# A change to a kernel

A Trainium2 kernel in Tile. Each change is traced through the code before it is run; then its result is given, and at the end why.

## The inputs

From the reference program:

~~~python
D_MODEL = 1024
BATCH = 1
SEQ = 128
DEPTH = 1
DEC_BATCH = 1
DEC_SEQ = 1024
PAST_LEN = 128
GRID_W = 64
N_HEADS = 8
N_KV_HEADS = 2
HEAD_DIM = 128
GROUP = N_HEADS // N_KV_HEADS
ATTN_WIDTH = N_HEADS * HEAD_DIM
KV_WIDTH = N_KV_HEADS * HEAD_DIM
POOL_WINDOWS = (2, 4, 8, 16)
N_POOL_GROUPS = 4
POOL_GROUP_DIM = 128
POOL_WIDTH = N_POOL_GROUPS * POOL_GROUP_DIM
IN_WIDTH = ATTN_WIDTH + 2 * KV_WIDTH + POOL_WIDTH + 2 * D_MODEL
SPLITS = (ATTN_WIDTH, ATTN_WIDTH + KV_WIDTH, ATTN_WIDTH + 2 * KV_WIDTH,
          ATTN_WIDTH + 2 * KV_WIDTH + POOL_WIDTH, ATTN_WIDTH + 2 * KV_WIDTH + POOL_WIDTH + D_MODEL)
D_FF = 2816
N_MOD = 9
ROPE_THETA = 10000.0
Q_BLOCK = 128
LN_EPS = 1e-6
RMS_EPS = 1e-6
ALPHA = (2.0 * DEPTH) ** 0.25
BETA = (8.0 * DEPTH) ** -0.25
kernel_name = "hybrid_flow_prefix_gqa_pool_macaron"
_drawn_inputs = setup_inputs
def setup_inputs(seed: int = 0) -> dict:
    key = jax.random.key(seed)
    ks = jax.random.split(key, 24)
    f32 = jnp.float32
    def nrm(k, shape, scale):
        return jax.random.normal(k, shape, f32) * scale
    return {
        'x_prompt': nrm(ks[0], (BATCH, SEQ, D_MODEL), 1.0),
        'x_sample': nrm(ks[1], (DEC_BATCH, DEC_SEQ, D_MODEL), 1.0),
        'cache_k': nrm(ks[2], (DEC_BATCH, DEPTH, PAST_LEN, N_KV_HEADS, HEAD_DIM), 1.0),
        'cache_v': nrm(ks[3], (DEC_BATCH, DEPTH, PAST_LEN, N_KV_HEADS, HEAD_DIM), 1.0),
        'c': nrm(ks[4], (DEC_BATCH, D_MODEL), 1.0),
        'c_ctx': nrm(ks[5], (D_MODEL,), 1.0),
        'w_mod': nrm(ks[6], (DEPTH, D_MODEL, N_MOD * D_MODEL), 0.1 * D_MODEL ** -0.5),
        'b_mod': nrm(ks[7], (DEPTH, N_MOD * D_MODEL), 0.01),
        'ln_g': 1.0 + nrm(ks[8], (DEPTH, 3, D_MODEL), 0.02),
        'ln_b': nrm(ks[9], (DEPTH, 3, D_MODEL), 0.02),
        'ffn1_w1': nrm(ks[10], (DEPTH, D_MODEL, 2 * D_FF), D_MODEL ** -0.5),
        'ffn1_w2': nrm(ks[11], (DEPTH, D_FF, D_MODEL), BETA * D_FF ** -0.5),
        'w_in': nrm(ks[12], (DEPTH, D_MODEL, IN_WIDTH), D_MODEL ** -0.5),
        'q_norm_g': 1.0 + nrm(ks[13], (DEPTH, HEAD_DIM), 0.02),
        'k_norm_g': 1.0 + nrm(ks[14], (DEPTH, HEAD_DIM), 0.02),
        'pool_w': nrm(ks[15], (DEPTH, N_POOL_GROUPS, POOL_GROUP_DIM, POOL_GROUP_DIM), POOL_GROUP_DIM ** -0.5),
        'pool_scale': 1.0 + nrm(ks[16], (DEPTH, POOL_WIDTH), 0.1),
        'w_up_attn': nrm(ks[17], (DEPTH, ATTN_WIDTH, D_MODEL), ATTN_WIDTH ** -0.5),
        'w_up_pool': nrm(ks[18], (DEPTH, POOL_WIDTH, D_MODEL), POOL_WIDTH ** -0.5),
        'w_out': nrm(ks[19], (DEPTH, D_MODEL, D_MODEL), BETA * D_MODEL ** -0.5),
        'ffn2_w1': nrm(ks[20], (DEPTH, D_MODEL, 2 * D_FF), D_MODEL ** -0.5),
        'ffn2_w2': nrm(ks[21], (DEPTH, D_FF, D_MODEL), BETA * D_FF ** -0.5),
    }
def setup_inputs(seed=0):
    import zlib
    import numpy as np
    out = dict(_drawn_inputs(seed))
    spreads = {}
    factors = {'cache_k': 8.0,
     'cache_v': 8.0,
     'c': 3.271,
     'b_mod': 3.966,
     'ffn1_w1': 5.971,
     'ffn1_w2': 5.94,
     'q_norm_g': 8.0,
     'k_norm_g': 8.213,
     'pool_w': 3.765,
     'pool_scale': 8.0,
     'w_up_attn': 8.0,
     'w_up_pool': 3.737,
     'w_out': 3.679,
     'ffn2_w1': 5.874,
     'ffn2_w2': 5.878}
    for name, (base, spread) in spreads.items():
        noise = np.random.default_rng([zlib.crc32(name.encode()), seed]).standard_normal(out[name].shape)
        drawn = base * np.exp(spread * noise) if base else spread * noise
        out[name] = __import__('jax').numpy.asarray(drawn.astype(out[name].dtype))
    for name, factor in factors.items():
        out[name] = (out[name] * factor).astype(out[name].dtype)
    return out
~~~

## The kernel

This version passes the check below. Parts that the changes do not touch are left out, as marked.

~~~python
from collections import deque
from contextlib import ExitStack
from functools import partial
import concourse.bass as bass
import concourse.tile as tile
from concourse import mybir
from concourse._compat import with_exitstack
from concourse.masks import make_identity
F32 = mybir.dt.float32
F32R = mybir.dt.float32r
BF16 = mybir.dt.bfloat16
AF = mybir.ActivationFunctionType
ALU = mybir.AluOpType
AX = mybir.AxisListType
P = 128
D = 1024
KC = 8
NF = 22
G = 3
GT = 384
NT = 1152
HD = 128
ALPHA = 2.0 ** 0.25
EPS = 1e-6
SCALE = float(HD) ** -0.5
WINDOWS = (2, 4, 8, 16)
CTX0 = 8
LAT0 = 8 + 128 + 16
PW = LAT0 + 1024 + 8
LAT, CTX = 0, 1
LAG = 3
DVE_KC = (1, 4, 6)
LATE = 3
ORDER = "SSSTVTVTV"
class Layer:
    def __init__(self, tc, a, ctx):
        self.tc, self.nc, self.a = tc, tc.nc, a
        self.side = deque()
        self.n = 0
        ep = ctx.enter_context
        self.const = ep(tc.tile_pool(name="const", bufs=1))
        self.ph = self.xs = self.hs = None
        self.feed = ep(tc.tile_pool(name="feed", bufs=1))
        self.mods = iter(())
        self.ps = ep(tc.tile_pool(name="ps", bufs=8, space=bass.MemoryType.PSUM))
        self.dram = ep(tc.tile_pool(name="dram", bufs=1, space=bass.MemoryType.DRAM))
    def name(self, s):
        self.n += 1
        return f"{s}_{self.n}"
    def add_side(self, gen):
        self.side.append(gen)
    def tick(self, n=1):
        for _ in range(n):
            while self.side:
                try:
                    next(self.side[0])
                    break
                except StopIteration:
                    self.side.popleft()
            else:
                next(self.mods, None)
    def flush(self):
        while self.side:
            self.tick()
    def bank(self):
        return self.ps.tile([P, 512], F32, tag="w", name=self.name("w"))
    def xslot(self, shape=(P, 2, GT)):
        return self.xs.tile(list(shape), F32R, tag="x", name=self.name("x"), bufs=12)
    def qslot(self):
        return self.hs.tile([P, 2, GT], F32, tag="q", name=self.name("q"), bufs=12)
    def kvslot(self, dt=F32R, shape=(P, 2, GT)):
        return self.hs.tile(list(shape), dt, tag="kv", name=self.name("kv"), bufs=12)
    def t(self, shape, tag, dt=F32, bufs=2, pool=None):
        return (pool or self.ph).tile(list(shape), dt, tag=tag, name=self.name(tag), bufs=bufs)
    def split(self, hi, lo, src):
        self.nc.scalar.activation(hi, src, AF.Copy)
        self.nc.vector.tensor_tensor(lo, src, hi.bitcast(F32), ALU.subtract)
    def load(self, out, src):
        self.last_load = self.nc.sync.dma_start(out, src).ins
    def raw_tile(self):
        return self.feed.tile([P, D], F32, tag="raw", name=self.name("raw"), bufs=5)
    def raw(self, src, n=D):
        r = self.raw_tile()[:, :n]
        self.load(r if len(src.shape) == 2 else r.rearrange("p (a b) -> p a b", a=src.shape[1]), src)
        return r
    def weight(self, src, n=D):
        r = self.raw(src, n)
        hi, lo = self.opnd()[:, :n], self.opnd()[:, :n]
        self.split(hi, lo, r)
        return hi, lo
    def mm3(self, out, lhs, rhs, start, stop):
        (lh, ll), (rh, rl) = lhs, rhs
        mm = partial(self.nc.tensor.matmul, skip_group_check=True)
        mm(out, lhsT=lh, rhs=rh, start=start, stop=False)
        mm(out, lhsT=lh, rhs=rl, start=False, stop=False)
        mm(out, lhsT=ll, rhs=rh, start=False, stop=stop)
    def transpose(self, out, src):
        self.nc.tensor.transpose(out, src, self.ident)
    def rows(self, t):
        return slice(t * P, (t + 1) * P)
    def setup(self):
        nc, a, c = self.nc, self.a, self.const
        self.sil_t = c.tile([P, 2, KC], F32, tag="silt", name="silt")
        nc.gpsimd.dma_start(self.sil_t, a["c_t"])
        ones = c.tile([1, P], F32, tag="ones", name="ones")
        nc.vector.memset(ones, 1.0)
        self.sil = []
        for cond in range(2):
            s = c.tile([P, D], F32, tag=f"sil{cond}", name=f"sil{cond}")
            row = self.raw_tile()
            nc.sync.dma_start(row[:1], a["c_rows"][cond])
            for h in range(2):
                cs = slice(h * 512, (h + 1) * 512)
                b = self.bank()
                nc.tensor.matmul(b, lhsT=ones, rhs=row[:1, cs], start=True, stop=True)
                nc.scalar.activation(s[:, cs], b, AF.Silu)
            self.sil.append(s)
        nc.scalar.activation(self.sil_t, self.sil_t, AF.Silu)
        self.bmod = c.tile([P, 72], F32, tag="bmod", name="bmod")
        nc.gpsimd.dma_start(self.bmod, a["b_mod"])
        self.ident = c.tile([P, P], F32, tag="ident", name="ident")
        make_identity(nc, self.ident)
        self.mhalf = c.tile([P, 16], F32, tag="mhalf", name="mhalf")
        nc.gpsimd.memset(self.mhalf, -0.5)
        self.mod = c.tile([P, 2, 72], F32, tag="mod", name="mod")
        self.modulators = [c.tile([P, 2, 2, KC], F32, tag=f"md{i}", name=f"md{i}") for i in range(3)]
        dd = lambda s, n: self.dram.tile(list(s), F32, tag=n, name=n)
        self.gate_d = [[dd((KC, P), f"gate{i}_{cond}") for cond in range(2)] for i in range(3)]
        self.x1_d = [dd((P, 3, D), f"x1_{g}") for g in range(G)]
        self.x2_d = [dd((P, D), "x2_c"), dd((P, 4, D), "x2_0"), dd((P, 4, D), "x2_1")]
        self.h_d = [[dd((P, 8, 2, 512), f"h{i}_{g}") for g in range(6)] for i in range(2)]
        self.fc_d = [dd((P, D), f"fc{i}") for i in range(2)]
        self.sg_d = [[dd((P, 2 * GT), f"sg_{g}_{d}") for d in range(KC)] for g in range(G)]
    def junk(self):
        if "tmp" in self.pools:
            return self.pools["tmp"].tile([P, D], BF16, tag="tmp", name=self.name("junk"), bufs=6)
        return self.t([P, D], "junk", dt=BF16, bufs=1)
    def mod_block(self, b, src):
        nc = self.nc
        w = self.raw(src)
        for cond in range(2):
            junk = self.junk()
            nc.vector.scalar_tensor_tensor(
                junk, w, 1.0, self.sil[cond], ALU.mult, ALU.mult,
                accum_out=self.mod[:, cond, b : b + 1],
            )
            yield
    def shift_scale(self, i, kind, cond, ks, m):
        b = self.bmod[:, (3 * i + kind) * KC + ks.start : (3 * i + kind) * KC + ks.stop]
        o = self.modulators[i][:, kind, cond, ks]
        if kind == 0:
            self.nc.vector.tensor_tensor(o, m, b, ALU.add)
        else:
            self.nc.vector.scalar_tensor_tensor(o, m, 1.0, b, ALU.add, ALU.add)
    def mod_head(self, kc):
        nc, a = self.nc, self.a
        if kc in DVE_KC:
            for part in range(2):
                col = part * KC + kc
                w = self.raw(a["w_mod_v"][DVE_KC.index(kc), part])
                for cond in range(2):
                    junk = self.junk()
                    m = self.mod[:, cond, col : col + 1]
                    nc.vector.scalar_tensor_tensor(
                        junk, w, 1.0, self.sil[cond], ALU.mult, ALU.mult, accum_out=m
                    )
                    self.shift_scale(0, part, cond, slice(kc, kc + 1), m)
            return
        acc = self.bank()
        unit = a["w_mod_h"][kc - sum(k < kc for k in DVE_KC)]
        for lo in range(0, KC, 4):
            w = self.raw(unit[:, lo : lo + 4].rearrange("p k c -> p (k c)")).rearrange("p (k c) -> p k c", k=4)
            for k in range(4):
                nc.tensor.matmul(
                    acc[:2, :256], lhsT=self.sil_t[:, :, lo + k], rhs=w[:, k, :],
                    start=lo + k == 0, stop=lo + k == KC - 1,
                )
        rows = self.pc()[:2, :256]
        nc.scalar.activation(rows, acc[:2, :256], AF.Copy)
        b = self.bank()
        for part in range(2):
            nc.tensor.transpose(b[:, 2 * part : 2 * part + 2], rows[:, part * P : (part + 1) * P], self.ident[:2, :2])
        for part in range(2):
            for cond in range(2):
                self.shift_scale(0, part, cond, slice(kc, kc + 1), b[:, 2 * part + cond : 2 * part + cond + 1])
    def mod_part(self, part):
        for b in range(part * KC, (part + 1) * KC):
            yield from self.mod_block(b, self.a["w_mod"][b - 2 * KC])
        nc, c = self.nc, self.const
        i, kind = divmod(part, 3)
        cols = slice(part * KC, (part + 1) * KC)
        for cond in range(2):
            m, b = self.mod[:, cond, cols], self.bmod[:, cols]
            if kind < 2:
                self.shift_scale(i, kind, cond, slice(0, KC), m)
            else:
                gt = c.tile([P, KC], F32, tag="gt", name=self.name("gt"), bufs=2)
                nc.vector.tensor_tensor(gt, m, b, ALU.add)
                if i != 1:
                    nc.vector.tensor_scalar(gt, gt, 0.5, None, ALU.mult)
                nc.gpsimd.dma_start(
                    self.gate_d[i][cond].rearrange("k p -> p k"), gt,
                    allow_slow_non_contiguous=True,
                )
        yield
    def modulate(self, slot, src, i, kc, g):
        m = self.raw_tile()[:, :GT]
        if g == 0:
            self.modulated(m[:, :P], src[:, :P], i, CTX, kc)
            self.modulated(m[:, P:], src[:, P:], i, LAT, kc)
        else:
            self.modulated(m, src, i, LAT, kc)
        self.split(slot[:, 0, :], slot[:, 1, :], m)
    def x_from_dram(self, src, i, g, out):
        for q in range(4):
            r = self.raw(src[g][:, :, q * 256 : (q + 1) * 256], 768)
            for k in range(2):
                b = self.bank()
                for t in range(3):
                    self.transpose(b[:, t * P : (t + 1) * P], r[:, t * 256 + k * P : t * 256 + (k + 1) * P])
                s = self.xslot()
                self.modulate(s, b[:, :GT], i, 2 * q + k, g)
                out.append(s)
                yield
    def norm_consts(self, i, pool):
        nc, a = self.nc, self.a
        lg = self.t([P, D], "lg", bufs=1, pool=pool)
        lb = self.t([P, D], "lb", bufs=1, pool=pool)
        with self.tc.issue_after(self.last_load):
            nc.sync.dma_start(lg, a["ln_g"][i].partition_broadcast(P))
            nc.sync.dma_start(lb, a["ln_b"][i].partition_broadcast(P))
        return lg, lb
    def norm_gates(self, i, pool):
        out = []
        for cond in range(2):
            t = self.t([P, D], f"gate{cond}", bufs=1, pool=pool)
            flat = self.gate_d[i][cond].rearrange("k p -> (k p)")
            self.nc.sync.dma_start(t, flat.partition_broadcast(P))
            out.append(t)
        return out
    def residual_norm(self, g, acc, *args):
        for j in range(3):
            yield from self.norm_tile(3 * g + j, (acc[0][j], acc[1][j]), *args)
    def norm_tile(self, t, acc, gates, aff, res_of, dst):
# ... lines 245 to 254 left out
        for h, cs in enumerate(halves):
            nc.vector.tensor_tensor(y[:, cs], acc[h], gate[:, cs], ALU.mult)
        yield
        nc.vector.scalar_tensor_tensor(y, res, ALPHA, y, ALU.mult, ALU.add, accum_out=mu)
        nc.vector.tensor_scalar(mu, mu, -1.0 / D, None, ALU.mult)
        nc.scalar.activation(res, y, AF.Square, bias=mu, accum_out=rs)
        nc.gpsimd.tensor_scalar(rs, rs, 1.0 / D, EPS, ALU.mult, ALU.add)
        nc.gpsimd.tensor_tensor(rs, rs, self.mhalf[:, 0:1], ALU.pow)
        yield
        nc.vector.scalar_tensor_tensor(y, y, mu, lg, ALU.add, ALU.mult)
        yield
        nc.vector.scalar_tensor_tensor(y, y, rs, lb, ALU.mult, ALU.add)
        nc.gpsimd.dma_start(dst(t), y)
        yield
    def open_pools(self, stack, name, tags):
        tile_pool = lambda t: self.tc.tile_pool(name=f"{name}_{t}", bufs=1, reuse_waits="tile")
        self.pools = {t: stack.enter_context(tile_pool(t)) for t in tags}
        self.ph = None
    def opnd(self):
        return self.pools["op"].tile([P, 1024], F32R, tag="op", name=self.name("op"), bufs=self.op_bufs)
    def tsum(self):
        return self.pools["ts"].tile([P, 2, 512], F32, tag="ts", name=self.name("ts"), bufs=2)
    def tmp(self):
        return self.pools["tmp"].tile([P, 512], F32, tag="tmp", name=self.name("tmp"), bufs=6)
    def pc(self, dt=F32):
        return self.pools["pc"].tile([P, 512], dt, tag="pc", name=self.name("pc"), bufs=12)
    def parted(self, src, tag, bufs):
        t = self.pools[tag].tile([P, 2, 512], F32R, tag=tag, name=self.name(tag), bufs=bufs)
        self.split(t[:, 0, :], t[:, 1, :], src)
        return t[:, 0, :], t[:, 1, :]
    def wide(self, src, n=1024):
        if n == 512:
            o = self.opnd()
            hi, lo = o[:, :512], o[:, 512:]
        else:
            hi, lo = self.opnd(), self.opnd()
        self.split(hi, lo, src)
        return hi, lo
    def flat(self, t):
        return t.rearrange("p a b -> p (a b)")
    def modulated(self, out, src, i, cond, kc):
        md = self.modulators[i]
        self.nc.scalar.activation(
            out, src, AF.Identity, bias=md[:, 0, cond, kc : kc + 1], scale=md[:, 1, cond, kc : kc + 1]
        )
    def piece_input(self, n, kc):
        m = self.pc()
        self.nc.sync.dma_start(m, self.a["x_l"][n, kc])
        self.modulated(m, m, 0, LAT, kc)
        return m
    def piece_dram(self, n, kc):
        r = self.raw(self.x2_d[1 + n][:, :, kc * P : (kc + 1) * P], 512)
        b = self.bank()
        for t in range(4):
            self.transpose(b[:, t * P : (t + 1) * P], r[:, t * P : (t + 1) * P])
        m = self.pc()
        self.modulated(m, b, 2, LAT, kc)
        return m
    def first_operand(self, piece, kc):
        self.A["A11" if kc < 4 else "A12"].append(self.parted(piece(0, kc), "ax", 8))
    def sum_operands(self, piece, k):
        tt = self.nc.vector.tensor_tensor
        s, r = piece(1, k), piece(1, k + 4)
        tt(s, s, r, ALU.add)
        self.A["S1"].append(self.parted(s, "b1", 8))
        tt(s, s, piece(0, k), ALU.subtract)
        self.A["S2"].append(self.parted(s, "b1", 8))
        return s, r, piece(0, k + 4)
    def last_operands(self, s, r, x):
        tt = self.nc.vector.tensor_tensor
        tt(x, x, s, ALU.subtract)
        self.A["S4"].append(self.parted(x, "b2", 12))
        tt(s, r, s, ALU.subtract)
        self.A["S3"].append(self.parted(s, "b2", 12))
        self.A["A22"].append(self.parted(r, "b2", 12))
    def ctx_x(self, x, i, kcs):
        for kc in kcs:
            m = self.pc()[:, :P]
            self.modulated(m, x[kc], i, CTX, kc)
            ks = slice(kc % 4 * P, (kc % 4 + 1) * P)
            self.split(self.xc[kc // 4][0][:, ks], self.xc[kc // 4][1][:, ks], m)
    def ctx_up(self, b, w, kc, n):
        hi, lo = self.wide(self.raw(w, 2 * n), 2 * n)
        ks = slice(kc % 4 * P, (kc % 4 + 1) * P)
        xh, xl = self.xc[kc // 4]
        for s in range(2):
            ns = slice(s * n, (s + 1) * n)
            self.mm3(b[s][:, :n], (xh[:, ks], xl[:, ks]), (hi[:, ns], lo[:, ns]), kc == 0, kc == KC - 1)
            yield
    def ctx_ffn(self, i, x, w1c, w1t, w2):
        nc = self.nc
        self.xc = [(self.pc(F32R), self.pc(F32R)) for _ in range(2)]
        x()
        yield
        acc = None
        for c in range(6):
            n = 256 if c == 5 else 512
            banks = [self.bank(), self.bank()]
            for kc in range(KC):
                yield from self.ctx_up(banks, w1t[kc] if c == 5 else w1c[c, kc], kc, n)
            h = self.pc()
            nc.scalar.activation(h[:, :n], banks[0][:, :n], AF.Silu)
            nc.vector.tensor_tensor(h[:, :n], h[:, :n], banks[1][:, :n], ALU.mult)
            if acc is None:
                acc = [self.bank(), self.bank()]
            b = self.bank()
            for j in range(n // P):
                self.transpose(b[:, j * P : (j + 1) * P], h[:, j * P : (j + 1) * P])
            hh, hl = self.pc(F32R), self.pc(F32R)
            self.split(hh[:, :n], hl[:, :n], b[:, :n])
            yield
            for j in range(n // P):
                f = 4 * c + j
                js = slice(j * P, (j + 1) * P)
                hi, lo = self.wide(self.raw(w2[f]))
                for d in range(2):
                    ds = slice(d * 512, (d + 1) * 512)
                    self.mm3(acc[d], (hh[:, js], hl[:, js]), (hi[:, ds], lo[:, ds]), f == 0, f == NF - 1)
                    yield
        for d in range(2):
            o = self.pc()
            nc.scalar.activation(o, acc[d], AF.Copy)
            nc.gpsimd.dma_start(self.fc_d[i][:, d * 512 : (d + 1) * 512], o)
            yield
    def up_unit(self, b, name, w, k, start, stop):
        ks = slice(k * P, (k + 1) * P)
        self.mm3(b, (w[0][:, ks], w[1][:, ks]), self.A[name][k], start, stop)
    def up_prod(self, b, name, w, start, ticks=1):
        for k in range(4):
            self.up_unit(b, name, w, k, start and k == 0, k == 3)
        self.tick(ticks)
        next(self.mods, None)
    def keep_h(self, m, n, h, h_d):
        f, kh = m % 11, m // 11
        self.nc.gpsimd.dma_start(h_d[f // 2][:, 2 * kh + n, f % 2, :], h)
    def h_sums(self, m, h1, h2, h_d):
        if m < 11:
            return
        nc = self.nc
        tt = nc.vector.tensor_tensor
        g, j = divmod(m - 11, 2)
        r = self.raw(h_d[g][:, 0:2, j, :])
        s2, s1 = r[:, :512], r[:, 512:]
        tt(s1, s1, h2, ALU.add)
        tt(s2, s1, s2, ALU.subtract)
        nc.gpsimd.dma_start(h_d[g][:, 4:6, j, :], r.rearrange("p (a b) -> p a b", a=2))
        for w, h in ((6, h1), (7, h2)):
            s = self.pc()
            tt(s, h, s2, ALU.subtract)
            nc.gpsimd.dma_start(h_d[g][:, w, j, :], s)
    def up_pair(self, m, w1, h_d):
        nc = self.nc
        add, sub = (partial(nc.vector.tensor_tensor, op=o) for o in (ALU.add, ALU.subtract))
        halves = lambda t: (t[:, :512], t[:, 512:])
        ra, rb = self.raw(w1[2 * m]), self.raw(w1[2 * m + 1])
        (b11, b21), (b12, b22) = halves(ra), halves(rb)
        hi, lo = self.wide(ra)
        Y = self.bank()
        self.up_prod(Y, "A11", (hi[:, :512], lo[:, :512]), True)
        s1 = self.tmp()
        nc.scalar.activation(s1, Y, AF.Copy)
# ... lines 416 to 418 left out
        sub(t[:, 1, :], b22, t[:, 0, :])
        t12 = self.wide(self.flat(t))
        Z = self.bank()
        self.up_prod(Z, "A12", (hi[:, 512:], lo[:, 512:]), True, 2)
        add(s1, Z, s1)
        nc.scalar.activation(s1, s1, AF.Silu)
        yield
        w22 = self.wide(b22, 512)
        X = self.bank()
        self.up_prod(X, "S1", [halves(w)[0] for w in t12], True)
        s5 = self.tmp()
        nc.scalar.activation(s5, X, AF.Copy)
        yield
        sub(b11, t[:, 1, :], b11)
        sub(b21, b21, t[:, 1, :])
        t34 = self.wide(ra)
        self.up_prod(Y, "S2", [halves(w)[1] for w in t12], False, 2)
        u2 = self.tmp()
        nc.scalar.activation(u2, Y, AF.Copy)
# ... lines 438 to 445 left out
        yield
        self.up_prod(Y, "A22", [halves(w)[1] for w in t34], False)
        sa = self.tmp()
        nc.scalar.activation(sa, Y, AF.Silu)
        nc.vector.tensor_tensor(s5, s5, sa, ALU.mult)
        self.keep_h(m, 1, s5, h_d)
        self.h_sums(m, u2, s5, h_d)
        yield
    def lead(self, w1, h_d, piece, make):
        nc = self.nc
        add, sub = (partial(nc.vector.tensor_tensor, op=o) for o in (ALU.add, ALU.subtract))
        copy = lambda out, b: nc.scalar.activation(out, b, AF.Copy)
        R = range(4)
        half = lambda ab, p, row: w1[2 * p + ab][:, row * 512 : (row + 1) * 512]
        part = lambda ab, p, row: self.raw(half(ab, p, row), 512)
        def prod(b, name, w, start):
            for k in range(4):
                self.up_unit(b, name, w, k, start and k == 0, k == 3)
        W = [self.wide(part(0, p, 0), 512) for p in R]
        Y = [self.bank() for p in R]
        for kc in range(4):
            make(kc)
            self.first_operand(piece, kc)
            for p in R:
                self.up_unit(Y[p], "A11", W[p], kc, kc == 0, kc == 3)
        s1 = [self.tmp() for p in R]
        for p in R:
            copy(s1[p], Y[p])
        W = [self.wide(part(0, p, 1), 512) for p in R]
        Z = [self.bank() for p in range(2)]
        S = []
        for k in range(4):
            make(4 + k)
            self.first_operand(piece, 4 + k)
            for p in range(2):
                self.up_unit(Z[p], "A12", W[p], k, k == 0, k == 3)
            S.append(self.sum_operands(piece, k))
        for p in R:
            if p >= 2:
                Z.append(self.bank())
                prod(Z[p], "A12", W[p], True)
            add(s1[p], Z[p], s1[p])
            nc.scalar.activation(s1[p], s1[p], AF.Silu)
        ts = [self.tsum() for _ in range(2)]
        T = [ts[p // 2][:, p % 2, :] for p in R]
        X, s5 = [], []
        for p in R:
            r = self.raw_tile()
            for ab in range(2):
                self.load(r[:, ab * 512 : (ab + 1) * 512], half(ab, p, 0))
            sub(T[p], r[:, 512:], r[:, :512])
            X.append(self.bank())
            prod(X[p], "S1", self.wide(T[p], 512), True)
        for p in R:
            r = part(1, p, 1)
            sub(T[p], r, T[p])
            prod(Y[p], "S2", self.wide(T[p], 512), False)
            self.last_operands(*S[p])
        for p in R:
            s5.append(self.pc())
            copy(s5[p], X[p])
            u2 = self.tmp()
            copy(u2, Y[p])
            prod(X[p], "S4", self.wide(part(1, p, 1), 512), False)
            add(u2, X[p], u2)
            nc.vector.tensor_tensor(u2, u2, s1[p], ALU.mult)
            self.keep_h(p, 0, u2, h_d)
        for p in R:
            r = part(0, p, 0)
            sub(r, T[p], r)
            prod(Y[p], "S3", self.wide(r, 512), False)
            add(s5[p], Y[p], s5[p])
            r = part(0, p, 1)
            sub(r, r, T[p])
            prod(Y[p], "A22", self.wide(r, 512), False)
            sa = self.tmp()
            nc.scalar.activation(sa, Y[p], AF.Silu)
            nc.vector.tensor_tensor(s5[p], s5[p], sa, ALU.mult)
            self.keep_h(p, 1, s5[p], h_d)
    def up(self, w1, h_d):
        cur = self.up_pair(4, w1, h_d)
        next(cur), next(cur)
        for m in range(4, NF):
            nxt = self.up_pair(m + 1, w1, h_d) if m + 1 < NF else iter(())
            for _ in range(3):
                next(cur)
            next(nxt, None)
            next(cur)
            next(nxt, None)
            next(cur)
            cur = nxt
    def down(self, i, w2, h_d, norms, order, half, last):
        nc = self.nc
        add, sub = (partial(nc.vector.tensor_tensor, op=o) for o in (ALU.add, ALU.subtract))
        groups = [(f, min(2, 11 - f)) for f in range(0, 11, 2)]
        ops = lambda: self.pools["so"].tile([P, 1024], F32R, tag="so", name=self.name("so"), bufs=14 if last else 6)
        where = {"M1": 0, "M2": 2, "M4": 3, "M6": 4, "M5": 5, "M3": 6, "M7": 7}
        chain = [None] * len(groups)
        def left(name, g):
            c = groups[g][1]
            r = self.raw(h_d[g][:, where[name], :c, :], c * 512)
            hi, lo = ops()[:, : c * 512], ops()[:, : c * 512]
            self.split(hi, lo, r)
            return hi, lo
        def weights(f, c, kh, cols):
            r = self.raw_tile()
            for j in range(c):
                self.load(r[:, j * 512 : (j + 1) * 512], w2[11 * kh + f + j][:, cols * 512 : (cols + 1) * 512])
            return r[:, : c * 512]
        def right(name, g):
# ... lines 556 to 572 left out
            return hi, lo
        def unit(acc, S, T, c, j, first, end):
            js = lambda k: slice(k * 512 + j * P, k * 512 + (j + 1) * P)
            for k in range(c):
                ks = slice(k * 512, (k + 1) * 512)
                self.mm3(acc[j], (S[0][:, js(k)], S[1][:, js(k)]), (T[0][:, ks], T[1][:, ks]), first and k == 0, end and k == c - 1)
        def product(name, acc, start, done, tail=2, ticks=1):
            kept = []
            for g, (f, c) in enumerate(groups):
                S, T = left(name, g), right(name, g)
# ... lines 583 to 595 left out
        X = [self.bank() for _ in range(4)]
        Y = [self.bank() for _ in range(4)]
# ... lines 598 to 604 left out
        def done2(j):
            copy(y2[j][:, 0, :], Y[j])
            self.add_side(norm(half[1] + j, y2[j]))
        product("M4", Y, False, done2)
        product("M3", X, False, lambda j: add(y1[j][:, 1, :], X[j], y1[j][:, 1, :]), ticks=3)
        Z = [self.bank() for _ in range(4)]
        def done1(j):
            add(y1[j][:, 0, :], Z[j], y1[j][:, 0, :])
            g = norm(half[0] + j, y1[j], fine=last and j == 3)
            if last:
                for _ in g:
                    pass
            else:
                self.add_side(g)
# ... lines 619 to 622 left out
    def ctx_sum(self, i):
        y = self.t([P, 2, 512], "yc", bufs=1)
        with self.tc.issue_after(self.last_load):
            self.nc.sync.dma_start(self.flat(y), self.fc_d[i])
        return y
    def norms(self, i, res_of, dst):
        nc, a = self.nc, self.a
        lg, lb, gl, gc = (self.t([P, D], "nc", bufs=4) for _ in range(4))
        with self.tc.issue_after(self.last_load):
            nc.sync.dma_start(lg, a["ln_g"][i].partition_broadcast(P))
            nc.sync.dma_start(lb, a["ln_b"][i].partition_broadcast(P))
            for cond, t in ((CTX, gc), (LAT, gl)):
                nc.sync.dma_start(t, self.gate_d[i][cond].rearrange("k p -> (k p)").partition_broadcast(P))
        def norm(t, y, fine=False):
            y = self.flat(y)
            gate = gc if t == 0 else gl
            res = self.t([P, D], "res", bufs=2)
            with self.tc.issue_after(self.last_load):
                nc.sync.dma_start(res, res_of(t))
            rs = self.t([P, 1], "rs")
            mu = self.t([P, 1], "mu")
            nc.vector.tensor_tensor(y, y, gate, ALU.mult)
            yield
            nc.vector.scalar_tensor_tensor(y, res, ALPHA, y, ALU.mult, ALU.add, accum_out=mu)
            nc.vector.tensor_scalar(mu, mu, -1.0 / D, None, ALU.mult)
            nc.scalar.activation(res, y, AF.Square, bias=mu, accum_out=rs)
            nc.gpsimd.tensor_scalar(rs, rs, 1.0 / D, EPS, ALU.mult, ALU.add)
            nc.gpsimd.tensor_tensor(rs, rs, self.mhalf[:, 0:1], ALU.pow)
            yield
            for cs in [slice(0, 512), slice(512, D)] if fine else [slice(0, D)]:
                nc.vector.scalar_tensor_tensor(y[:, cs], y[:, cs], mu, lg[:, cs], ALU.add, ALU.mult)
                nc.vector.scalar_tensor_tensor(y[:, cs], y[:, cs], rs, lb[:, cs], ALU.mult, ALU.add)
                (nc.sync if last_stage(i) else nc.gpsimd).dma_start(dst(t)[:, cs], y[:, cs])
            yield
        return norm
    def ffn(self, i, head, res_of, dst, order, half, beside=None):
        a, tc = self.a, self.tc
        s = str(1 + i // 2)
        h_d = self.h_d[i // 2]
        self.op_bufs = 8
        tags = ("op", "pc", "ax", "tmp", "b1", "ts", "b2") if i == 0 else ("op", "tmp", "pc", "b1", "ts", "b2", "ax")
        with ExitStack() as st:
            self.open_pools(st, "up" + s, tags)
            self.A = {n: [] for n in ("A11", "A12", "A22", "S1", "S2", "S3", "S4")}
            piece, make, ctx_x, mods = head()
            self.lead(a["w1_" + s], h_d, piece, make)
            self.mods = mods
            self.add_side(self.ctx_ffn(i // 2, ctx_x, a["w1c_" + s], a["w1t_" + s], a["w2_" + s]))
            self.up(a["w1_" + s], h_d)
            self.flush()
            for _ in self.mods:
                pass
        if beside:
            beside()
        with ExitStack() as st:
            self.open_pools(st, "down" + s, ("op", "tc", "so", "y", "rest") if i == 0 else ("op", "tc", "y", "rest", "so"))
            self.ph = self.pools["rest"]
            self.down(i // 2, a["w2_" + s], h_d, lambda: self.norms(i, res_of, dst), order, half, last_stage(i))
    def head_input(self):
        nc, a = self.nc, self.a
        def ctx_x():
            for q in range(4):
                x = self.pc()
                nc.sync.dma_start(x[:, :256], a["x_c"][q])
                self.ctx_x({q: x[:, :P], q + 4: x[:, P:256]}, 0, (q, q + 4))
        def mods():
            for part in range(2, 5):
                yield from self.mod_part(part)
        return self.piece_input, self.mod_head, ctx_x, mods()
    def head_dram(self):
        def ctx_x():
            r = self.raw(self.x2_d[0])
            for k in range(0, KC, 4):
                b = self.bank()
                for j in range(4):
                    self.transpose(b[:, j * P : (j + 1) * P], r[:, (k + j) * P : (k + j + 1) * P])
                self.ctx_x({k + j: b[:, j * P : (j + 1) * P] for j in range(4)}, 2, range(k, k + 4))
        return self.piece_dram, lambda kc: None, ctx_x, self.mod_part(8)
    def x2_of(self, t):
        return self.x2_d[0] if t == 0 else self.x2_d[1 + (t - 1) // 4][:, (t - 1) % 4]
    def down_unit(self, acc, w, lhs, j, first, last):
        js = slice(j * P, (j + 1) * P)
        for part, wi, f, l in ((0, 0, first, False), (0, 1, False, False), (1, 0, False, last)):
            for h in range(2):
                self.nc.tensor.matmul(
                    acc[h][j], lhsT=lhs[:, part, js], rhs=w[wi][:, h * 512 : (h + 1) * 512], start=f, stop=l
                )
    def group_down(self, units, lhs):
        acc = [[self.bank() for _ in range(3)] for _ in range(2)]
        n = units.shape[0]
        for kc in range(n):
            w = self.weight(units[kc])
            self.tick()
            for j in range(3):
                self.down_unit(acc, w, lhs[kc], j, kc == 0, kc == n - 1)
        return acc
    def mixer_in(self, first, pool):
        nc, a, tc = self.nc, self.a, self.tc
        self.kT = [(self.kvslot(), self.kvslot()) for _ in range(G)]
        self.v = [(self.kvslot(shape=(P, 3, 256)), self.kvslot(shape=(P, 3, 256))) for _ in range(G)]
        self.kc_T = pool.tile([P, 2, P], F32, tag="kcT", name="kcT")
        self.vc = [pool.tile([P, 256], F32R, tag=f"vc{i}", name=f"vc{i}") for i in range(2)]
        with tc.tile_pool(name="pq", bufs=2, reuse_waits="tile") as pq:
            self.ph = pq
            qg = pq.tile([P, 2, HD], F32, tag="qg", name="qg", bufs=1)
            nc.sync.dma_start(qg[:, 0, :], a["q_norm_g"].partition_broadcast(P))
            nc.sync.dma_start(qg[:, 1, :], a["k_norm_g"].partition_broadcast(P))
            for i in range(4):
                nc.gpsimd.memset(self.pin[i][:, :CTX0], 0.0)
                nc.gpsimd.memset(self.pin[i][:, CTX0 + P : LAT0], 0.0)
                nc.gpsimd.memset(self.pin[i][:, PW - 8 :], 0.0)
            ck = pq.tile([P, 2, P], F32, tag="kvs", name="ck")
            nc.sync.dma_start(ck, a["cache_k"])
            self.split(self.kT[0][0][:, :, :P], self.kT[0][1][:, :, :P], ck)
            cv = pq.tile([P, 256], F32, tag="kvs", name="cv")
# ... lines 738 to 747 left out
    def rope_table(self, t, w, qg, pq):
        nc = self.nc
        cs = self.t([P, 2, 64], "cs", pool=pq)
        nc.sync.dma_start(cs, self.a["rope"][:, t])
        tb = self.t([P, 4, 64], "tb", pool=pq)
        for k, (trig, half) in enumerate(((0, 0), (1, 1), (1, 0), (0, 1))):
            nc.gpsimd.tensor_tensor(tb[:, k, :], cs[:, trig, :], qg[:, w, half * 64 : half * 64 + 64], ALU.mult)
        return tb
    def rms_scale(self, ss, n, scale):
        nc = self.nc
        r = self.t([P, 8], "rr")
        nc.gpsimd.tensor_scalar(r[:, :n], ss, 1.0 / HD, EPS, ALU.mult, ALU.add)
        nc.gpsimd.tensor_tensor(r[:, :n], r[:, :n], self.mhalf[:, :n], ALU.pow)
        if scale != 1.0:
            nc.gpsimd.tensor_scalar(r[:, :n], r[:, :n], scale, None, ALU.mult)
        return r[:, :n]
    def rope(self, x, o, tb, nh, pq):
        nc = self.nc
        bc = lambda k: tb[:, k, :].unsqueeze(1).broadcast_to([P, nh, 64])
        x1, x2 = x[:, :, :64], x[:, :, 64:]
        for dst, y1, y2, k, op in ((o[:, :, :64], x1, x2, 0, ALU.subtract), (o[:, :, 64:], x1, x2, 2, ALU.add)):
            tt = self.t([P, 8, 64], "rt", pool=pq, bufs=1)[:, :nh, :]
            nc.vector.tensor_tensor(dst, y1, bc(k), ALU.mult)
            nc.vector.tensor_tensor(tt, y2, bc(k + 1), ALU.mult)
            nc.vector.tensor_tensor(dst, dst, tt, op)
# ... lines 773 to 833 left out
    def feature_block(self, w, xT):
        wh, wl = self.weight(w)
        acc = self.bank()
        for kc in range(KC):
            if kc == 2:
                self.tick()
            ks = slice(kc * P, (kc + 1) * P)
            x = xT[kc]
            self.mm3(acc[:, :GT], (wh[:, ks], wl[:, ks]), (x[:, 0, :], x[:, 1, :]), kc == 0, kc == KC - 1)
        return acc
    def project(self, g, xT, qg, pq, nxt):
        nc, a = self.nc, self.a
        def pin(i):
            acc = self.feature_block(a["w_pin"][i], xT)
            dst = self.pin[i]
            if g == 0:
                nc.scalar.activation(dst[:, CTX0 : CTX0 + P], acc[:, :P], AF.Copy)
                nc.scalar.activation(dst[:, LAT0 : LAT0 + 256], acc[:, P:GT], AF.Copy)
            else:
                o = LAT0 + g * GT - P
                nc.scalar.activation(dst[:, o : o + GT], acc[:, :GT], AF.Copy)
        for i in range(4 if g + 1 < G else 4 - LATE):
            pin(i)
        def keyvals():
            kv = [self.bank() for _ in range(3)]
            for u in range(4):
                wh, wl = self.weight(a["w_kv"][u])
                self.tick()
                for k2 in range(2):
                    kc = 2 * u + k2
                    ws = slice(k2 * 512, (k2 + 1) * 512)
                    for j in range(3):
                        js = slice(j * P, (j + 1) * P)
                        self.mm3(kv[j], (xT[kc][:, 0, js], xT[kc][:, 1, js]), (wh[:, ws], wl[:, ws]), kc == 0, kc == KC - 1)
            self.add_side(self.keys(g, kv, qg, pq))
        def gate(d):
            sg = self.t([P, 2, GT], "sg")
            for s in range(2):
                acc = self.feature_block(a["w_gate"][2 * d + s], xT)
                nc.scalar.activation(sg[:, s, :], acc[:, :GT], AF.Sigmoid)
            nc.gpsimd.dma_start(self.sg_d[g][d], sg.rearrange("p a b -> p (a b)"))
# ... lines 875 to 892 left out
            def late():
                for i in range(4 - LATE, 4):
                    pin(i)
                    yield
            self.late = late()
    def pooling(self, pool):
        nc, a = self.nc, self.a
        pwh, pwl = self.weight(a["pool_w"], 4 * P)
        psc = pool.tile([P, 4], F32, tag="psc", name="psc")
        nc.sync.dma_start(psc, a["pool_scale"])
        edge = pool.tile([P, 4, 16], F32, tag="edge", name="edge")
# ... lines 904 to 983 left out
    def scores(self, t, hp, s, qh, ql):
# ... lines 985 to 987 left out
        S = []
# ... lines 989 to 1007 left out
    def probs(self, s, pr, pT):
        for c in range(G):
            b = self.bank()
            for j in range(3):
                self.transpose(b[:, j * P : (j + 1) * P], pr[:, c, j * P : (j + 1) * P])
            ph, pl = pT[c]
            self.split(ph[:, :, s, :], pl[:, :, s, :], b[:, :GT].rearrange("p (j t) -> p j t", j=3))
            yield
# ... lines 1016 to 1033 left out
    def attention(self, pool):
# ... lines 1035 to 1038 left out
        def start(k):
            if k >= len(pairs):
                return
            t, hp = pairs[k]
            g, j = divmod(t, 3)
            qh = self.t([P, 2, P], "qh", dt=F32R, pool=self.mix)
            ql = self.t([P, 2, P], "ql", dt=F32R, pool=self.mix)
            self.split(qh, ql, self.q[g][hp][:, :, j * P : (j + 1) * P])
            st[k] = [qh, ql, None]
# ... lines 1048 to 1051 left out
        V = nothing
        for n in range(n2 + LAG + 2):
# ... lines 1054 to 1056 left out
            S = T = nothing
            if n < n2:
                S = self.scores(*pairs[k], s, st[k][0], st[k][1])
            m = n - LAG
            if 0 <= m < n2:
# ... lines 1062 to 1064 left out
                T = self.probs(sm, pr.pop(m), st[km][2])
            m = n - LAG - 2
            if m >= 0 and m % 2 == 0:
                V = self.values(*pairs[m // 2], st.pop(m // 2)[2])
# ... lines 1069 to 1085 left out
        for kc in range(KC):
# ... lines 1087 to 1108 left out
    def run(self):
# ... lines 1110 to 1112 left out
        with ExitStack() as right:
            def beside():
                self.xs = right.enter_context(tc.tile_pool(name="xs", bufs=1, side="right", reuse_waits="tile"))
# ... lines 1116 to 1124 left out
    def mixer(self, x):
        tc = self.tc
        with tc.tile_pool(name="pin", bufs=1, reuse_waits="tile") as pool, tc.tile_pool(
            name="hs", bufs=1, reuse_waits="tile"
        ) as self.hs:
            self.pin = [pool.tile([P, PW], F32, tag=f"pin{i}", name=f"pin{i}") for i in range(4)]
            self.q = [[self.qslot() for _ in range(4)] for _ in range(G)]
            with tc.tile_pool(name="mix", bufs=1, reuse_waits="tile") as mix:
                self.mix = mix
                def mods():
                    for part in (5, 6, 7):
                        yield from self.mod_part(part)
                self.mods = mods()
                self.mixer_in(x, mix)
                with tc.tile_pool(name="at", bufs=1, reuse_waits="tile") as ap:
                    self.ph = ap
                    self.attention(ap)
            with tc.tile_pool(name="uo", bufs=1, reuse_waits="tile") as ap:
# ... lines 1143 to 1153 left out
def last_stage(i):
    return i == 2
@with_exitstack
def layer_kernel(ctx: ExitStack, tc: tile.TileContext, a):
    Layer(tc, a, ctx).run()
_OUTS = {"y": (NT, D), "new_k": (P, 256), "new_v": (P, 256)}
def _layout(inputs):
# ... lines 1161 to 1163 left out
    def cols(w, nb):
        k = w.shape[0] // P
        return con(w.reshape(k, P, nb, P).transpose(2, 1, 0, 3)).reshape(nb, P, k * P)
    def paired(w):
        b = cols(w, w.shape[1] // P)
        n = b.shape[0] // 2
        return con(b.reshape(2, n, P, -1).transpose(1, 0, 2, 3)).reshape(2 * n, P, -1)
    def chunks(w, at, n, width):
        b = w.reshape(KC, P, 2, -1)[..., at : at + n * width].reshape(KC, P, 2, n, width)
        return con(b.transpose(3, 0, 1, 2, 4)).reshape(n, KC, P, 2 * width)
    x = np.concatenate([f["x_prompt"][0], f["x_sample"][0]], axis=0)
    w_in = f["w_in"][0]
    wm = f["w_mod"][0]
# ... lines 1177 to 1230 left out
def kernel(**inputs):
# ... lines 1232 to 1235 left out
    a = {k: nc.dram_tensor(k, v.shape, F32, kind="ExternalInput").ap() for k, v in arrays.items()}
    for k, shape in _OUTS.items():
        a[k] = nc.dram_tensor(k, shape, F32, kind="ExternalOutput").ap()
# ... lines 1239 to 1249 left out
~~~

## The check

Each version is built for the chip and then run in the instruction-level simulator with its race detector on. The run must end, and the outputs must be finite and agree with the reference within bounds. A version can fail by a data race, a semaphore race, a deadlock, NaN or inf, wrong values, a read of memory that it has not written, or a refusal by the build. The simulator fills memory that was never written with NaN and refuses most reads of bytes that still belong to an earlier tile. Tile gives a tile its slot at its first write; tiles of one tag take their slots in the order in which the code first writes them, while other ready work may be reordered; a deadlock over slots is found when the kernel is built.

## Change 1, to the kernel above

~~~diff
--- before.py
+++ after.py
@@ -101,20 +101,10 @@
     def setup(self):
         nc, a, c = self.nc, self.a, self.const
         self.sil_t = c.tile([P, 2, KC], F32, tag="silt", name="silt")
-        nc.gpsimd.dma_start(self.sil_t, a["c_t"])
-        ones = c.tile([1, P], F32, tag="ones", name="ones")
-        nc.vector.memset(ones, 1.0)
-        self.sil = []
-        for cond in range(2):
-            s = c.tile([P, D], F32, tag=f"sil{cond}", name=f"sil{cond}")
-            row = self.raw_tile()
-            nc.sync.dma_start(row[:1], a["c_rows"][cond])
-            for h in range(2):
-                cs = slice(h * 512, (h + 1) * 512)
-                b = self.bank()
-                nc.tensor.matmul(b, lhsT=ones, rhs=row[:1, cs], start=True, stop=True)
-                nc.scalar.activation(s[:, cs], b, AF.Silu)
-            self.sil.append(s)
+        nc.sync.dma_start(self.sil_t, a["c_t"])
+        self.ones = c.tile([1, P], F32, tag="ones", name="ones")
+        nc.vector.memset(self.ones, 1.0)
+        self.sil = [c.tile([P, D], F32, tag=f"sil{cond}", name=f"sil{cond}") for cond in range(2)]
         nc.scalar.activation(self.sil_t, self.sil_t, AF.Silu)
         self.bmod = c.tile([P, 72], F32, tag="bmod", name="bmod")
         nc.gpsimd.dma_start(self.bmod, a["b_mod"])
@@ -131,6 +121,17 @@
         self.h_d = [[dd((P, 8, 2, 512), f"h{i}_{g}") for g in range(6)] for i in range(2)]
         self.fc_d = [dd((P, D), f"fc{i}") for i in range(2)]
         self.sg_d = [[dd((P, 2 * GT), f"sg_{g}_{d}") for d in range(KC)] for g in range(G)]
+    def spread(self, cond, rows):
+        for h, row in enumerate(rows):
+            b = self.bank()
+            self.nc.tensor.matmul(b, lhsT=self.ones, rhs=row[:1], start=True, stop=True)
+            self.nc.scalar.activation(self.sil[cond][:, h * 512 : (h + 1) * 512], b, AF.Silu)
+    def head_chunk(self, src):
+        tag = "b2" if self.chunks < 8 else "b1"
+        self.chunks += 1
+        w = self.pools[tag].tile([P, D], F32, tag=tag, name=self.name("wm"), bufs=12 if tag == "b2" else 8)
+        self.load(w if len(src.shape) == 2 else w.rearrange("p (a b) -> p a b", a=src.shape[1]), src)
+        return w
     def junk(self):
         if "tmp" in self.pools:
             return self.pools["tmp"].tile([P, D], BF16, tag="tmp", name=self.name("junk"), bufs=6)
@@ -157,7 +158,7 @@
         if kc in DVE_KC:
             for part in range(2):
                 col = part * KC + kc
-                w = self.raw(a["w_mod_v"][DVE_KC.index(kc), part])
+                w = self.head_chunk(a["w_mod_v"][DVE_KC.index(kc), part])
                 for cond in range(2):
                     junk = self.junk()
                     m = self.mod[:, cond, col : col + 1]
@@ -169,7 +170,7 @@
         acc = self.bank()
         unit = a["w_mod_h"][kc - sum(k < kc for k in DVE_KC)]
         for lo in range(0, KC, 4):
-            w = self.raw(unit[:, lo : lo + 4].rearrange("p k c -> p (k c)")).rearrange("p (k c) -> p k c", k=4)
+            w = self.head_chunk(unit[:, lo : lo + 4].rearrange("p k c -> p (k c)")).rearrange("p (k c) -> p k c", k=4)
             for k in range(4):
                 nc.tensor.matmul(
                     acc[:2, :256], lhsT=self.sil_t[:, :, lo + k], rhs=w[:, k, :],
@@ -297,8 +298,12 @@
         self.nc.scalar.activation(
             out, src, AF.Identity, bias=md[:, 0, cond, kc : kc + 1], scale=md[:, 1, cond, kc : kc + 1]
         )
+    def piece_place(self, n, kc):
+        if n == 0 and kc >= 4:
+            return self.pools["b2"].tile([P, 512], F32, tag="b2", name=self.name("xp"), bufs=12)
+        return self.pc()
     def piece_input(self, n, kc):
-        m = self.pc()
+        m = self.piece_place(n, kc)
         self.nc.sync.dma_start(m, self.a["x_l"][n, kc])
         self.modulated(m, m, 0, LAT, kc)
         return m
@@ -307,21 +312,25 @@
         b = self.bank()
         for t in range(4):
             self.transpose(b[:, t * P : (t + 1) * P], r[:, t * P : (t + 1) * P])
-        m = self.pc()
+        m = self.piece_place(n, kc)
         self.modulated(m, b, 2, LAT, kc)
         return m
     def first_operand(self, piece, kc):
-        self.A["A11" if kc < 4 else "A12"].append(self.parted(piece(0, kc), "ax", 8))
+        m = piece(0, kc)
+        self.first.append(m)
+        self.A["A11" if kc < 4 else "A12"].append(self.parted(m, "ax", 8))
     def sum_operands(self, piece, k):
         tt = self.nc.vector.tensor_tensor
         s, r = piece(1, k), piece(1, k + 4)
         tt(s, s, r, ALU.add)
         self.A["S1"].append(self.parted(s, "b1", 8))
-        tt(s, s, piece(0, k), ALU.subtract)
+        return s, r
+    def next_operand(self, k, s, r):
+        self.nc.vector.tensor_tensor(s, s, self.first[k], ALU.subtract)
         self.A["S2"].append(self.parted(s, "b1", 8))
-        return s, r, piece(0, k + 4)
-    def last_operands(self, s, r, x):
+    def last_operands(self, k, s, r):
         tt = self.nc.vector.tensor_tensor
+        x = self.first[k + 4]
         tt(x, x, s, ALU.subtract)
         self.A["S4"].append(self.parted(x, "b2", 12))
         tt(s, r, s, ALU.subtract)
@@ -383,7 +392,8 @@
         for k in range(4):
             self.up_unit(b, name, w, k, start and k == 0, k == 3)
         self.tick(ticks)
-        next(self.mods, None)
+        if name in ("A12", "S2", "A22"):
+            next(self.mods, None)
     def keep_h(self, m, n, h, h_d):
         f, kh = m % 11, m // 11
         self.nc.gpsimd.dma_start(h_d[f // 2][:, 2 * kh + n, f % 2, :], h)
@@ -461,25 +471,31 @@
         def prod(b, name, w, start):
             for k in range(4):
                 self.up_unit(b, name, w, k, start and k == 0, k == 3)
+        def ready(kc):
+            make(kc)
+            self.first_operand(piece, kc)
+        ready(0)
         W = [self.wide(part(0, p, 0), 512) for p in R]
         Y = [self.bank() for p in R]
         for kc in range(4):
-            make(kc)
-            self.first_operand(piece, kc)
+            ready(kc + 1)
+            if kc == 2:
+                W2 = [self.wide(part(0, p, 1), 512) for p in R]
             for p in R:
                 self.up_unit(Y[p], "A11", W[p], kc, kc == 0, kc == 3)
+        W = W2
         s1 = [self.tmp() for p in R]
         for p in R:
             copy(s1[p], Y[p])
-        W = [self.wide(part(0, p, 1), 512) for p in R]
         Z = [self.bank() for p in range(2)]
         S = []
         for k in range(4):
-            make(4 + k)
-            self.first_operand(piece, 4 + k)
+            if k < 3:
+                ready(5 + k)
+            if k >= 2:
+                S += [self.sum_operands(piece, j) for j in (2 * k - 4, 2 * k - 3)]
             for p in range(2):
                 self.up_unit(Z[p], "A12", W[p], k, k == 0, k == 3)
-            S.append(self.sum_operands(piece, k))
         for p in R:
             if p >= 2:
                 Z.append(self.bank())
@@ -496,11 +512,12 @@
             sub(T[p], r[:, 512:], r[:, :512])
             X.append(self.bank())
             prod(X[p], "S1", self.wide(T[p], 512), True)
+            self.next_operand(p, *S[p])
         for p in R:
             r = part(1, p, 1)
             sub(T[p], r, T[p])
             prod(Y[p], "S2", self.wide(T[p], 512), False)
-            self.last_operands(*S[p])
+            self.last_operands(p, *S[p])
         for p in R:
             s5.append(self.pc())
             copy(s5[p], X[p])
@@ -663,6 +680,7 @@
         tags = ("op", "pc", "ax", "tmp", "b1", "ts", "b2") if i == 0 else ("op", "tmp", "pc", "b1", "ts", "b2", "ax")
         with ExitStack() as st:
             self.open_pools(st, "up" + s, tags)
+            self.first = []
             self.A = {n: [] for n in ("A11", "A12", "A22", "S1", "S2", "S3", "S4")}
             piece, make, ctx_x, mods = head()
             self.lead(a["w1_" + s], h_d, piece, make)
@@ -688,7 +706,17 @@
         def mods():
             for part in range(2, 5):
                 yield from self.mod_part(part)
-        return self.piece_input, self.mod_head, ctx_x, mods()
+        self.chunks = 0
+        rows = [self.pc() for _ in range(4)]
+        for h, row in enumerate(rows):
+            nc.sync.dma_start(row[:1], a["c_rows"][h // 2][:, h % 2 * 512 : (h % 2 + 1) * 512])
+        def make(kc):
+            if kc == 0:
+                self.spread(0, rows[:2])
+            self.mod_head(kc)
+            if kc == 0:
+                self.spread(1, rows[2:])
+        return self.piece_input, make, ctx_x, mods()
     def head_dram(self):
         def ctx_x():
             r = self.raw(self.x2_d[0])
~~~

### Trace

1. The hunks, in order.
 - `setup`: the `sil_t` load moves to the sync queue, `ones` becomes `self.ones`, and the two `sil` tiles are declared but not filled.
 - New `spread` (one PSUM bank per half, writes `self.sil`) and `head_chunk` (tags `b2`, then `b1`).
 - `mod_head`: its weight loads leave `raw` for `head_chunk`.
 - `piece_place`: pieces n=0, kc>=4 go to tag `b2`.
 - `first_operand` keeps its piece in `self.first`; `sum_operands` is split, adding `next_operand`; `last_operands` takes an index.
 - `up_prod` advances `mods` for only three product names.
 - `lead`: operand preparation runs one trip ahead, `W2` is made early, and the S1/S2 work moves.
 - `ffn` resets `self.first`; `head_input` loads four `pc` rows and wraps `make`.

2. Who fills `sil` before its first read? `make(0)` runs `spread(0, rows[:2])`, `mod_head(0)`, then `spread(1, rows[2:])`. kc=0 is not in `DVE_KC`, so `mod_head(0)` reads only `sil_t`. The first reader of `sil` is `mod_head(1)`, called by `ready(1)`. By then both conditions have columns 0:512 and 512:1024 written. Later `mod_block` reads come after `lead`. The write precedes every read.

3. Are the spread operands legal and written? `row[:1]` is [1,512] F32, loaded from `c_rows[h // 2]` with columns (h % 2)*512 onward: h=0,1 give condition 0 and h=2,3 give condition 1. `lhsT=self.ones` is [1,128], written by the memset, so the output [128,512] fills exactly one 2 KiB bank, as the Trainium skill's PSUM page permits. Only partition 0 of `row` is written and only partition 0 is read. The layout of `c_rows` lies in `_layout`, which is left out; the removed line loaded `c_rows[cond]` into the two-dimensional `row[:1]`, consistent with [1,1024], which the new column slice suits.

4. Do `head_chunk` tiles fit their tags? Each kc consumes two chunks: two parts on the vector path, or `lo` = 0 and 4 on the matmul path. kc 0..3 make chunks 0..7 in `b2`; kc 4..7 make chunks 8..15 in `b1`. [P,1024] F32 is 4096 bytes per partition, equal to the operands' [P,2,512] F32R, and `bufs` stays 12 and 8. No pool grows. The tile is two-dimensional, as `rearrange("p (k c) -> p k c", k=4)` expects.

5. Tag `b2` by count: 8 chunks plus `xp` for kc 4..7 is 12. Then `last_operands` writes 12 more. For p=0 it subtracts into `first[4]`, splits it into S4, then makes S3 and A22: three of the 8 slots left by chunks. p=1 brings six, p=2 nine with `first[4]` and `first[5]` released. At p=3, S4 is the tenth tile, with 8+3=11 slots available; S3 takes the eleventh; A22 needs the twelfth, held by `first[7]`, whose last reader is the S4 split just before. It closes exactly. For i=2 there are no chunks, so 4+12 tiles is the same bound.

6. Tag `b1`: chunks 8..15 belong to kc 4..7. S1 is first written at k=2, after `ready(7)`, so every chunk reader precedes it in code. S1 (4) plus S2 (4) is 8 live tiles for 8 slots.

7. Tag `pc`, 12 slots. In order: four rows, a temporary at kc 0,2,3,5,7, and `first[0..3]`. Rows die in `spread`; temporaries die after their two transposes. At k=2, `sum_operands(0)` and `(1)` take four; at k=3 another four. Live: 4+8=12. Question: would strict rotation deadlock, since `first[0]` outlives later temporaries? Allocation 18 on a strict ring would be `first[0]`'s slot, released only by `next_operand(0)`. But slots come from a free pool. The old code also kept `s`, `r`, `x` alive while shorter tiles came and went: on a ring, its k=2 `r` would land on the held `s` of k=0. So holding non-oldest tiles is not a stop. The kc=7 temporary is freed by transposes queued ahead of the k=2 product. After that, `s5` takes four only once `next_operand` and `last_operands` have freed all twelve.

8. `lead` by hand. `ready(0)`; A11 trips kc=0..3 call `ready(1)`..`ready(4)`, so `A["A11"][kc]` exists in each. A12 trip k=0 calls `ready(5)`, k=1 `ready(6)`, k=2 `ready(7)`, k=3 none; `A["A12"][k]` is kc=4+k, made a trip earlier. `sum_operands(0)` needs modulators 0 and 4; all eight exist by `ready(7)`. At k=2, j=(0,1); at k=3, j=(2,3); `S` has four entries in order.

9. Values: S1 = s+r is split before `next_operand` subtracts `first[p]`, giving the old S2. `first[0..3]` is only read by its own A11 split and not modified in between. `last_operands` forms x−s, r−s and r as before. All four S2 tiles are made in the X loop, ahead of `prod(Y[p], "S2", ...)`.

10. Tags `op` and `raw`: `W` takes four `op` slots and `W2` four, exactly `op_bufs` = 8. The next `wide` comes in the S1 loop, behind the products that release `W`. `raw` slots are released by their splits, which need no later matmul. `ax`: 4+4 of 8.

11. PSUM: before Y, spread and `mod_head(0)` cycle through banks. In A11, Y 4 plus acc and b is 6; in A12, Y 4 + Z 2 + 2 is 8. For i=2, `piece_dram` banks are transient beside six. Z 2 and 3 then make 8, and X reuses Z's banks after `add`.

12. Fewer `next(self.mods)`: `ffn` still ends with `for _ in self.mods`, before `down` reads the gates. `last_load` is set through `self.load` in `head_chunk`. New vector operands all start at partition 0, so the quadrant warning does not apply; the `sil_t` load is ordered by Tile's own semaphores.

13. Weighing: the tightest places are `pc` at twelve of twelve and `b2` at A22(3), closed by the release of the `rows` tiles and by the S4 split of `first[7]`. The riskiest new access is the read of `self.sil` in `mod_head(1)`, closed by `self.spread(1, rows[2:])` in `make(0)`. No fault was found; the remaining doubt is the unseen `c_rows` layout and slot scheduling at exact capacity. The version is expected to pass.

Verdict before the run: it passes the check (chance of passing: 85 in 100).

### Result

The version passed the check. It also gave the right result on a Trainium2 chip.

## Why change 1 passed

A near version deadlocked:

~~~text
DeadlockException: Deadlock detected!
Tile w_3361_17394 (needed by I-17395, InstMatmult from kernel.py::98) is waiting for a slot of tag 'w' of pool 'ps' (bufs=8); all of that tag's slots are held by w_3258_16959, w_3259_16960, w_3260_16961, w_3261_16962, w_3337_17277, w_3344_17310, w_3351_17343, w_3358_17376.
Tile raw_3398_17561 (needed by I-17562, InstDMACopy from kernel.py::79) is waiting for a slot of tag 'raw' of pool 'feed' (bufs=5); all of that tag's slots are held by raw_3360_17392, raw_3366_17423, raw_3374_17461, raw_3382_17499, raw_3390_17537.
If the tiles on a line above must be live at the same time, raise bufs= for their tag or give some of them another tag.
[cut]
~~~

From that version to this one (the hunks that bear on the fault; 2 others are left out):

~~~diff
--- before.py
+++ after.py
@@ -299,6 +299,10 @@
             out, src, AF.Identity, bias=md[:, 0, cond, kc : kc + 1], scale=md[:, 1, cond, kc : kc + 1]
         )
+    def piece_place(self, n, kc):
+        if n == 0 and kc >= 4:
+            return self.pools["b2"].tile([P, 512], F32, tag="b2", name=self.name("xp"), bufs=12)
+        return self.pc()
     def piece_input(self, n, kc):
-        m = self.pc()
+        m = self.piece_place(n, kc)
         self.nc.sync.dma_start(m, self.a["x_l"][n, kc])
         self.modulated(m, m, 0, LAT, kc)
@@ -309,9 +313,11 @@
         for t in range(4):
             self.transpose(b[:, t * P : (t + 1) * P], r[:, t * P : (t + 1) * P])
-        m = self.pc()
+        m = self.piece_place(n, kc)
         self.modulated(m, b, 2, LAT, kc)
         return m
     def first_operand(self, piece, kc):
-        self.A["A11" if kc < 4 else "A12"].append(self.parted(piece(0, kc), "ax", 8))
+        m = piece(0, kc)
+        self.first.append(m)
+        self.A["A11" if kc < 4 else "A12"].append(self.parted(m, "ax", 8))
     def sum_operands(self, piece, k):
         tt = self.nc.vector.tensor_tensor
@@ -320,10 +326,10 @@
         self.A["S1"].append(self.parted(s, "b1", 8))
         return s, r
-    def next_operand(self, piece, k, s, r):
-        self.nc.vector.tensor_tensor(s, s, piece(0, k), ALU.subtract)
+    def next_operand(self, k, s, r):
+        self.nc.vector.tensor_tensor(s, s, self.first[k], ALU.subtract)
         self.A["S2"].append(self.parted(s, "b1", 8))
-    def last_operands(self, piece, k, s, r):
+    def last_operands(self, k, s, r):
         tt = self.nc.vector.tensor_tensor
-        x = piece(0, k + 4)
+        x = self.first[k + 4]
         tt(x, x, s, ALU.subtract)
         self.A["S4"].append(self.parted(x, "b2", 12))
@@ -506,10 +513,10 @@
             X.append(self.bank())
             prod(X[p], "S1", self.wide(T[p], 512), True)
-            self.next_operand(piece, p, *S[p])
+            self.next_operand(p, *S[p])
         for p in R:
             r = part(1, p, 1)
             sub(T[p], r, T[p])
             prod(Y[p], "S2", self.wide(T[p], 512), False)
-            self.last_operands(piece, p, *S[p])
+            self.last_operands(p, *S[p])
         for p in R:
             s5.append(self.pc())
@@ -674,4 +681,5 @@
         with ExitStack() as st:
             self.open_pools(st, "up" + s, tags)
+            self.first = []
             self.A = {n: [] for n in ("A11", "A12", "A22", "S1", "S2", "S3", "S4")}
             piece, make, ctx_x, mods = head()
~~~

The easiest place to break is the S1 loop in `lead` during the second feed-forward, where pieces come from `piece_dram`. There `Y` keeps four banks open through its S2, S3 and A22 products, which all come later, and each `X.append(self.bank())` takes another. At p=3 that is 4+4, all eight `bufs` of tag `w`.

The near version called `next_operand(piece, p, *S[p])` there, and `piece(0, k)` needs a bank for its transposes. Its message fits by name count: each trip makes seven names, so the X banks are w_3337, w_3344, w_3351 and w_3358, and w_3361 follows raw_3360 in the fourth `next_operand`. `Y` (likely w_3258 to w_3261) cannot finish, because the S2 products need the S2 operand that this very piece feeds. X also stays open until `add(u2, X[p], u2)`, behind its S4 product, which needs the S4 operands that `last_operands` makes later. The raw line follows from it: raw_3360 waits for that bank, and raw_3366 to raw_3390, eight apart, are the pieces of `last_operands`.

Now `self.first.append(m)` keeps each piece, and `self.first[k]` and `self.first[k + 4]` replace the refetches, so no transpose asks for a ninth bank. `piece_place` puts pieces 4 to 7 in `b2`, leaving `pc` at 4+8=12. The message gives the waiting tiles and the holders of the eight slots; the links that close the cycle are read from the code.

The trace in hindsight. Step 11 comes nearest: it counts `Y`, `Z` and `X` to eight banks, but does not say that `next_operand` must need no bank there, the point the near run shows. Step 13 therefore ranks `pc` and `b2` as tightest and misses the full PSUM in the S1 loop.

Step 10 is false in "raw slots are released by their splits": a `piece_dram` raw is released by its four transposes, which need a bank, and the S1 loop's raw by `sub`.

Step 7 is false in "only once `next_operand` and `last_operands` have freed all twelve": four freed slots suffice, and `next_operand` alone frees `first[0..3]`.

Its slot counts, and step 5's, recount correctly. The pass settles the doubts on `c_rows`, which rested on the omitted `_layout`, and on slots at exact capacity.

To carry over. When operand preparation moves into a loop whose accumulators fill every PSUM bank, check whether it still transposes through a bank, in each variant of the piece function, and whether an open accumulator waits for that operand.
